# A change to a kernel

A Trainium2 kernel in Tile. Each change is traced through the code before it is run; then its result is given, and at the end why.

## The inputs

From the reference program:

~~~python
D_MODEL = 1024
BATCH = 1
SEQ = 2048
DEPTH = 1
CTX_LEN = 256
GRID_W = 64
CHUNK = 128
ROWS_PER_CHUNK = CHUNK // GRID_W
GM_HEADS = 8
GM_HEAD_DIM = 128
GM_WIDTH = GM_HEADS * GM_HEAD_DIM
SSD_HEADS = 16
SSD_HEAD_DIM = 64
SSD_WIDTH = SSD_HEADS * SSD_HEAD_DIM
SSD_STATE = 128
SSD_GROUPS = 2
SSD_HPG = SSD_HEADS // SSD_GROUPS
SSD_CONV = 5
SSD_CHUNK = 128
CONV_CH = SSD_WIDTH + 2 * SSD_GROUPS * SSD_STATE
SSD_IN_WIDTH = SSD_WIDTH + CONV_CH + 2 * SSD_HEADS
MIX_WIDTH = GM_WIDTH + SSD_WIDTH
IN_WIDTH = 2 * GM_WIDTH + SSD_IN_WIDTH
FFN_HIDDEN = -(-8 * D_MODEL // (3 * 256)) * 256
N_MOD = 6
EPS = 1e-6
kernel_name = "hybrid_gmlp_ssd_dit_block"
_first_inputs = setup_inputs
_narrow_inputs = setup_inputs
~~~

The reference program's inputs, by name, type and shape:

~~~text
x: float32 [1, 2048, 1024]
c: float32 [1, 1024]
ctx: float32 [1, 256, 1024]
c_ctx: float32 [1024]
w_ada: float32 [1, 1024, 6144]
b_ada: float32 [1, 6144]
norm1_w: float32 [1, 1024]
w_in: float32 [1, 1024, 4640]
gm_norm_w: float32 [1, 1024]
gm_ws: float32 [1, 8, 128, 128]
gm_bs: float32 [1, 8, 128]
conv_w: float32 [1, 5, 1536]
conv_b: float32 [1, 1536]
ssd_A_log: float32 [1, 2, 16]
ssd_dt_bias: float32 [1, 2, 16]
ssd_D: float32 [1, 16]
ssd_norm_w: float32 [1, 1024]
w_out: float32 [1, 2048, 1024]
norm2_w: float32 [1, 1024]
ffn_w13: float32 [1, 1024, 5632]
ffn_w2: float32 [1, 2816, 1024]
final_norm_w: float32 [1024]
~~~

## The kernel

This version passes the check below. Parts that the changes do not touch are left out, as marked.

~~~python
from contextlib import ExitStack
import concourse.bass as bass
import concourse.tile as tile
from concourse import bass_utils, mybir
from concourse._compat import with_exitstack
F32 = mybir.dt.float32
F32R = mybir.dt.float32r
I32 = mybir.dt.int32
AF = mybir.ActivationFunctionType
ALU = mybir.AluOpType
PSUM = bass.MemoryType.PSUM
P = 128
D = 1024
KT = D // P
SEQ = 2048
CTX = 256
NCH = SEQ // P
NCC = CTX // P
TB = 512
BLK = 1024
NH = 16
HD = 64
STR_P = (1, 2, 6, 5, 7, 3, 4)
# ... lines 24 to 30 stand in the diff
NREC = 2
# ... lines 32 to 38 stand in the diff
XBC_ORDER = (8, 10, 9, 11, 0, 1, 2, 3, 4, 5, 6, 7)
HID = 2816
NJ = HID // P
EPS = 1e-6
GELU_C = 0.7978845608028654
GELU_A = 0.044715
U_XBC = 0
U_U = U_XBC + 12
U_V = U_U + 8
U_Z = U_V + 8
U_O = U_Z + 8
U_F = U_O + 16
N_UNITS = U_F + 3 * NJ
V_BADA = 0
V_N1 = 48
V_N2 = 56
V_FN = 64
V_SN = 72
V_GN = 80
V_CB = 88
V_CW = 100
V_N = V_CW + 60
C_LE = 0
C_GT = 128
C_GE = 256
C_LT = 384
C_ID = 512
C_N = 640
R_X = 0
R_B = 512
R_C = 640
R_WF = 768
R_WB = 896
R_N = 1024
@with_exitstack
def kernel_body(ctx: ExitStack, tc: tile.TileContext, xT, ctxp, cc, crow, wad1, wad2, vecs, rows,
                             gmb, wall, wdt, gmw, csts, outT, dbg=None):
    nc = tc.nc
    V, S, G, PE, DMA = nc.vector, nc.scalar, nc.gpsimd, nc.tensor, nc.sync
    keep = ctx.enter_context(tc.tile_pool(name="keep", bufs=1))
    pjs = ctx.enter_context(ExitStack())
    wp = pjs.enter_context(tc.tile_pool(name="wp", bufs=NWP, side="right"))
    ws = pjs.enter_context(tc.tile_pool(name="ws", bufs=2, side="right"))
    ap_ = pjs.enter_context(tc.tile_pool(name="act", bufs=16, side="right"))
    psm = ctx.enter_context(tc.tile_pool(name="psm", bufs=4, space=PSUM))
    pss = ctx.enter_context(tc.tile_pool(name="pss", bufs=4, space=PSUM))
    mix = ctx.enter_context(ExitStack())
    xi = mix.enter_context(tc.tile_pool(name="xin", bufs=NX))
    sp = mix.enter_context(tc.tile_pool(name="sml", bufs=8))
    cst = mix.enter_context(tc.tile_pool(name="cst", bufs=1))
    tpa = mix.enter_context(tc.tile_pool(name="tmpa", bufs=NTMA))
    def tma():
        return tpa.tile([P, 520], F32, name="tma", tag="tma")
    tmp = tma
# ... lines 93 to 113 left out
    x2scr = [tc.dram_tile([P, SEQ], F32, name=f"x2scr{i}") for i in range(8)]
    ascr = [[tc.dram_tile([7, P, TB], F32, name=f"ascr{b}_{i}") for i in range(NJ // 2)] for b in range(2)]
    cscr = {(p, k): tc.dram_tile([P, TB], F32, name=f"cscr{p}_{k}") for p in STR_P[2:] for k in range(4)}
# ... lines 117 to 131 left out
    def ada_load(n):
        for _ in range(n):
            w = actt().bitcast(F32).rearrange("p a b -> p (a b)")
            DMA.dma_start(w, wad1[len(ada_w)])
            ada_w.append(w)
    def ada_mm(nb, rs):
# ... lines 138 to 140 left out
        r = tmp()
        V.tensor_scalar(out=r[0:2, :TB], in0=pr[0:2, :], scalar1=0.5, scalar2=None, op0=ALU.mult)
        rs.append(r)
# ... lines 144 to 149 left out
    def ada_rest(mk):
        sb = []
        for i in range(2):
# ... lines 153 to 156 left out
            sb.append(r)
# ... lines 158 to 175 left out
    def unit(u):
        assert order[upos[1]] == u
        upos[1] += 1
        while upos[0] < min(len(order), upos[1] + PRE):
            fifo.append(load_unit(order[upos[0]]))
            upos[0] += 1
        return fifo.pop(0)
# ... lines 183 to 190 left out
    def mm3(ps, terms, late=False):
        n = len(terms)
        if late:
            for i, (lh, ll, rh, rl) in enumerate(terms):
                PE.matmul(ps, lhsT=lh, rhs=rh, start=(i == 0), stop=False)
                PE.matmul(ps, lhsT=ll, rhs=rh, start=False, stop=False)
            for i, (lh, ll, rh, rl) in enumerate(terms):
                PE.matmul(ps, lhsT=lh, rhs=rl, start=False, stop=(i == n - 1))
            return
        for i, (lh, ll, rh, rl) in enumerate(terms):
# ... lines 201 to 203 left out
    def newton(ms, w):
# ... lines 205 to 209 left out
        for _ in range(3):
# ... lines 211 to 222 left out
    def sq_acc(acc, x, mk, eng=V):
        sq = mk()
        S.activation(sq[:, :TB], x, AF.Square)
        if acc is None:
            return sq
        eng.tensor_tensor(out=acc[:, :TB], in0=acc[:, :TB], in1=sq[:, :TB], op=ALU.add)
        return acc
    def rstd_store(acc, dst, mk):
        ps = smp()
        PE.matmul(ps, lhsT=ones, rhs=acc[:, :TB], start=True, stop=True)
        rb = rstd_of(ps, TB, mk)
        DMA.dma_start(dst, rb[0:1, :TB])
    def stats_x(tb, mk):
        acc = None
        for k in range(KT):
            t = mk()
            DMA.dma_start(t[:, :TB], xT[k * P:(k + 1) * P, tb * TB:(tb + 1) * TB])
            acc = sq_acc(acc, t[:, :TB], mk)
            yield
        yield
        rstd_store(acc, rscr[tb], mk)
# ... lines 244 to 248 left out
    def modulate(xt, rb, dst, eng, a, sh):
        xt, rb = xt[:, :TB], rb[:, :TB]
        hi, lo = dst[:, 0, :], dst[:, 1, :]
        if eng is V:
# ... lines 253 to 260 left out
    def load_h1(tb, rb):
        hs = []
        for k in range(KT):
            t = xin()
            DMA.dma_start(t[:, :TB], xT[k * P:(k + 1) * P, tb * TB:(tb + 1) * TB])
            h = actt()
            modulate(t, rb, h, (G, V)[MOD1[k]], a1[:, k, 0:1], m_sb[:, k, 0:1])
            hs.append(h)
        return hs
    def sum_sq(xs, n, eng=V):
        acc = None
        for x in xs:
            sq = tma()
            S.activation(sq[:, :n], x, AF.Square)
            if acc is not None:
                eng.tensor_tensor(out=acc[:, :n], in0=acc[:, :n], in1=sq[:, :n], op=ALU.add)
            else:
                acc = sq
        ps = smp()
        PE.matmul(ps[:, :n], lhsT=ones, rhs=acc[:, :n], start=True, stop=True)
# ... lines 281 to 285 left out
    for k in range(KT):
        t = xin()
        DMA.dma_start(t[:, :TB], xT[k * P:(k + 1) * P, 2 * TB:3 * TB])
        x2s.append(t[:, :TB])
# ... lines 290 to 293 left out
    for i in range(KT // 2):
        t = wp.tile([P, D], F32R, name="wlo", tag="wlo").bitcast(F32)
        DMA.dma_start(t[:, :2 * NX2], ctxp[i])
        xcs.append(t[:, :2 * NX2])
    x3t = [wp.tile([P, D], F32R, name="whi", tag="whi").bitcast(F32) for _ in range(4)]
    x3s = [x3t[k // 2][:, (k % 2) * TB:(k % 2 + 1) * TB] for k in range(KT)]
    def first_units():
        fifo.append(load_unit(order[upos[0]]))
        upos[0] += 1
    def load_x3():
        for k in range(KT):
            DMA.dma_start(x3s[k], xT[k * P:(k + 1) * P, 3 * TB:4 * TB])
# ... lines 306 to 351 left out
    def dt_block(c0, stat):
        nch = sum(n for n, _ in stat) // P
        dfs = []
        for n, xs in stat:
# ... lines 356 to 359 left out
            df = tmp()
            S.copy(df[0:64, :n], pd[0:64, :n])
            dfs.append((df, n))
# ... lines 363 to 381 left out
        f, b = slice(0, 16), slice(16, 32)
# ... lines 383 to 387 left out
        cs = slice(c0, c0 + nch)
# ... lines 389 to 401 left out
    def conv(raw, ch, n):
        acc = tma()
        S.activation(acc[:, :n], raw[:, 0:n], AF.Identity, scale=cw[:, ch, 0:1], bias=cw[:, ch, 5:6])
        for j in range(1, 5):
            V.scalar_tensor_tensor(out=acc[:, :n], in0=raw[:, j:j + n], scalar=cw[:, ch, j:j + 1], in1=acc[:, :n],
                                   op0=ALU.mult, op1=ALU.add)
        th = tma()
        S.activation(th[:, :n], acc[:, :n], AF.Tanh)
        V.scalar_tensor_tensor(out=acc[:, :n], in0=th[:, :n], scalar=1.0, in1=acc[:, :n], op0=ALU.add, op1=ALU.mult)
        return acc
# ... lines 412 to 421 left out
    def xbc(blk, hs, hc, tail):
        tb0 = blk * 2
        bt = {}
        def convs(ch, raws, rc):
            return (conv(rc, ch, 256) if rc is not None else None), [conv(raws[j], ch, TB) for j in range(2)]
        def finish(ch, oc, os):
            if oc is not None:
                to_tok(oc, 256, 4, ch)
                yield
            for j in range(2):
# ... lines 432 to 437 left out
                if ch >= 10:
# ... lines 439 to 442 left out
                    for c in range(4):
                        cs = slice(c * P, (c + 1) * P)
# ... lines 445 to 452 left out
        def mm_ctx(ch, u, raws, rc):
            hi, lo = u
            psc = mmp()
            cs = slice(256, 258) if ch >= 10 else slice(0, 258)
# ... lines 457 to 462 left out
        def mm_x(ch, u, raws, j, late=False):
            hi, lo = u
            ps = mmp()
            mm3(ps, [(hi[:, k * P:(k + 1) * P], lo[:, k * P:(k + 1) * P], hs[j][k][:, 0, :], hs[j][k][:, 1, :]) for k in range(KT)], late)
            S.copy(raws[j][:, 2:514], ps)
            if j == 0:
                G.tensor_copy(raws[1][:, 0:2], raws[0][:, 512:514])
                if blk == 1:
                    G.tensor_copy(halo[:, ch, :], raws[0][:, 2:4])
            else:
                G.tensor_copy(raws[0][:, 514:516], raws[1][:, 2:4])
                if blk == 1:
# ... lines 475 to 477 left out
        def bufs(ch):
            return [xin() for _ in range(2)], (tmp() if hc is not None and ch < 10 else None)
        pre = {}
        if hc is not None:
            for ch in XBC_ORDER[:NSK]:
                pre[ch] = (unit(U_XBC + ch),) + bufs(ch)
# ... lines 484 to 486 left out
        s1 = s2 = s3 = None
        for ch in XBC_ORDER:
            if s1 is not None:
                s3, s2 = s2, (s1[0],) + convs(*s1)
# ... lines 491 to 494 left out
            else:
                u = unit(U_XBC + ch)
                raws, rc = bufs(ch)
                if hc is not None:
                    mm_ctx(ch, u, raws, rc)
                else:
                    G.memset(raws[0][:, 0:2], 0.0)
                for j in range(2):
                    mm_x(ch, u, raws, j)
                    yield
                    if j == 0 and s3 is not None:
                        yield from finish(*s3)
                        s3 = None
            if s3 is not None:
                yield from finish(*s3)
                s3 = None
            s1 = (ch, raws, rc)
        next(tail)
        s1 = (s1[0],) + convs(*s1)
        yield from finish(*s2)
        next(tail, None)
        yield from finish(*s1)
    def gelu2(ps, mk):
        s = mk()
        S.activation(s[:, :TB], ps, AF.Square, scale=GELU_A ** 0.5)
        V.scalar_tensor_tensor(out=s[:, :TB], in0=s[:, :TB], scalar=1.0, in1=ps, op0=ALU.add, op1=ALU.mult)
        S.activation(s[:, :TB], s[:, :TB], AF.Tanh, scale=GELU_C)
        V.scalar_tensor_tensor(out=s[:, :TB], in0=s[:, :TB], scalar=1.0, in1=ps, op0=ALU.add, op1=ALU.mult)
        return s
    def stat_terms(hs, c, us, off):
        j, cc_ = divmod(c, 4)
        cs = slice(cc_ * P, (cc_ + 1) * P)
        r = []
        for k in range(KT):
            hi, lo = us[k // 2]
            fs = slice((k % 2) * TB, (k % 2 + 1) * TB)
            r.append((hs[j][k][:, 0, cs], hs[j][k][:, 1, cs], hi[:, fs], lo[:, fs]))
        return r
    def proj_u(blk, hs):
        for h0 in range(0, 8, 2):
            us = [unit(U_U + h0), unit(U_U + h0 + 1)]
            for j in range(2):
                ts_ = slice((blk * 2 + j) * TB, (blk * 2 + j + 1) * TB)
                for i, (hi, lo) in enumerate(us):
                    m = tmp()
                    DMA.dma_start(m[:, :TB], mscr[h0 + i][:, ts_])
                    ps = mmp()
                    mm3(ps, [(hi[:, k * P:(k + 1) * P], lo[:, k * P:(k + 1) * P], hs[j][k][:, 0, :], hs[j][k][:, 1, :]) for k in range(KT)])
# ... lines 543 to 549 stand in the diff
            for h in range(4):
                hd = hh * 4 + h
                gw = sp.tile([P, 2, P], F32, name="gw", tag="gw", bufs=2)
                DMA.dma_start(gw[:, 0, :], gmw[:, hd * P:(hd + 1) * P])
                DMA.dma_start(gw[:, 1, :], gmb[:, hd * P:(hd + 1) * P].broadcast_to([P, P]))
                ps = smp()
                for c in range(4):
                    PE.matmul(ps[:, c * P:(c + 1) * P], lhsT=vh[c][:, h * P:(h + 1) * P], rhs=gw[:, 0, :], start=True, stop=True)
                m = tmp()
                V.scalar_tensor_tensor(out=m[:, :TB].rearrange("p (c x) -> p c x", x=P), in0=ps.rearrange("p (c x) -> p c x", x=P),
                                       scalar=vec[:, V_GN + hd:V_GN + hd + 1], in1=gw[:, 1:2, :].broadcast_to([P, 4, P]),
                                       op0=ALU.mult, op1=ALU.add)
                DMA.dma_start(mscr[hd][:, ts_], m[:, :TB])
        prev = None
        for hh in range(2):
            us = [unit(U_V + hh * 4 + i) for i in range(4)]
            for j in range(2):
                vh = []
                for c in range(4):
                    ps = mmp()
                    mm3(ps, stat_terms(hs, j * 4 + c, us, 0))
                    v = gelu2(ps, xin)
                    sq = tmp()
                    ms = sml()[:, :4]
                    for h in range(4):
                        S.activation(sq[:, h * P:(h + 1) * P], v[:, h * P:(h + 1) * P], AF.Square, accum_out=ms[:, h:h + 1])
                    V.tensor_scalar(out=ms, in0=ms, scalar1=1.0 / P, scalar2=4 * EPS, op0=ALU.mult, op1=ALU.add)
                    r = newton(ms, 4)
                    V.tensor_tensor(out=v[:, :TB].rearrange("p (a b) -> p a b", b=P), in0=v[:, :TB].rearrange("p (a b) -> p a b", b=P),
                                    in1=bc(r.rearrange("p (a o) -> p a o", o=1), P), op=ALU.mult)
# ... lines 580 to 589 stand in the diff
            for c in range(8):
                ps = mmp()
                mm3(ps, stat_terms(hs, c, us, 0))
                t = tmp()
# ... lines 594 to 600 stand in the diff
        V.tensor_tensor(out=xd[:, :TB].rearrange("p (a b) -> p a b", b=HD),
                        in0=rc[:, R_X:R_X + TB].rearrange("p (a b) -> p a b", b=HD),
                        in1=bc(ddt[:, ci, o:o + 8].rearrange("p (a o) -> p a o", o=1), HD), op=ALU.mult)
        ps = smp()
        PE.matmul(ps, lhsT=rc[:, R_B:R_B + P], rhs=xd[:, :TB], start=True, stop=True)
        return ps
    def state_step(pool, rc, g, ci, d, h):
        ps = state_in(rc, g, ci, d)
        if h is None:
            hn = pool.tile([P, TB], F32, name=f"h{d}{g}", tag=f"h{d}{g}")
            V.tensor_copy(hn, ps)
            return hn
        o = d * 16 + g * 8
        t = tma()
        V.tensor_tensor(out=t[:, :TB].rearrange("p (a b) -> p a b", b=HD), in0=h.rearrange("p (a b) -> p a b", b=HD),
                        in1=bc(tot[:, ci, o:o + 8].rearrange("p (a o) -> p a o", o=1), HD), op=ALU.mult)
        V.tensor_tensor(out=h, in0=t[:, :TB], in1=ps, op=ALU.add)
        return h
    hst = {}
    def load_rec(pool, ci, g, full):
        rc = pool.tile([P, R_N], F32, name="rec_sb", tag="rec_sb")
        w = R_N if full else R_C
        DMA.dma_start(rc[:, :w], rec[ci // 4][g][ci % 4][:, :w])
        return rc
    def ssd_ctx(rp, hp):
        for g in range(2):
            c0, c1 = load_rec(rp, 16, g, False), load_rec(rp, 17, g, False)
            for d, order in ((0, ((16, c0), (17, c1))), (1, ((17, c1), (16, c0)))):
                h = None
                for ci, rc in order:
                    h = state_step(hp, rc, g, ci, d, h)
                hst[(d, g)] = h
                yield
    def ssd_bwd(rp, hp, chunks):
        for c in chunks:
            for g in range(2):
                DMA.dma_start(hscr[c][:, g * TB:(g + 1) * TB], hst[(1, g)])
# ... lines 638 to 644 stand in the diff
        return {"rc": load_rec(rp, c, g, True)}
    def y_seg(st, c, g):
        rc = st["rc"]
        Gt = []
        for q in range(2):
            h0 = g * 8 + q * 4
            fb, bb = tma()[:, :TB], tma()[:, :TB]
            o = ((c % 4) * 32 + h0) * P
            DMA.dma_start(fb, fscr[c // 4][:, o:o + TB].broadcast_to([P, TB]))
            DMA.dma_start(bb, fscr[c // 4][:, o + 16 * P:o + 16 * P + TB].broadcast_to([P, TB]))
            A = tma()[:, :TB]
            for e in range(4):
                es = slice(e * P, (e + 1) * P)
                h = h0 + e
                S.activation(bb[:, es], bb[:, es], AF.Identity, bias=nacs[:, c, h:h + 1])
                V.scalar_tensor_tensor(out=fb[:, es], in0=fb[:, es], scalar=acs[:, c, h:h + 1], in1=bb[:, es], op0=ALU.subtract, op1=ALU.min)
                S.activation(A[:, es], rc[:, R_WF:R_WF + P], AF.Copy, scale=dt_sb[:, c, h:h + 1])
                V.scalar_tensor_tensor(out=A[:, es], in0=rc[:, R_WB:R_WB + P], scalar=dt_sb[:, c, 16 + h:17 + h], in1=A[:, es], op0=ALU.mult, op1=ALU.add)
# ... lines 663 to 669 stand in the diff
            G.tensor_tensor(out=h3(xd), in0=h3(rc[:, R_X:R_X + TB]), in1=hv(ddt[:, c, g * 8:g * 8 + 8]), op=ALU.mult)
            st["xd"] = xd
# ... lines 672 to 678 stand in the diff
        py, pf, pb = smp(), smp(), smp()
        PE.matmul(pf, lhsT=rc[:, R_C:R_C + P], rhs=h, start=True, stop=True)
        PE.matmul(pb, lhsT=rc[:, R_C:R_C + P], rhs=hb, start=True, stop=True)
        for e in range(8):
            PE.matmul(py[:, e * HD:(e + 1) * HD], lhsT=Gt[e // 4][:, (e % 4) * P:(e % 4 + 1) * P],
                      rhs=rc[:, R_X + e * HD:R_X + (e + 1) * HD], start=True, stop=True)
# ... lines 685 to 691 stand in the diff
            G.tensor_tensor(out=h3(h), in0=h3(h), in1=hv(tot[:, c, g * 8:g * 8 + 8]), op=ALU.mult)
            V.tensor_tensor(out=h, in0=h, in1=pS, op=ALU.add)
        V.tensor_tensor(out=ya, in0=ya, in1=yb, op=ALU.add)
# ... lines 695 to 713 stand in the diff
            for i in range(4):
                PE.transpose(out=ps[:, i * P:(i + 1) * P], in_=ys[g][:, i * P:(i + 1) * P], identity=ident)
            t = tma()[:, :TB]
# ... lines 717 to 723 stand in the diff
        st[0] = y_load(rp, *its[0])
        yield from y_seg(st[0], *its[0])
        st[1] = y_load(rp, *its[1])
        ys, ms, norm, store = [], None, None, None
        for i, (c, g) in enumerate(its):
            if i + 1 < len(its):
                yield from y_seg(st[i + 1], *its[i + 1])
            if norm is not None:
                yield from y_norm(*norm[:2])
                norm, store = None, (norm[0], norm[2])
            if g == 0:
                ys, ms = [], sml()[:, :2]
            y = yield from y_out(st.pop(i), c, g, ms)
            ys.append(y)
            if i + 2 < len(its):
                st[i + 2] = y_load(rp, *its[i + 2])
            if store is not None and g == 0:
                yield from y_store(*store)
                store = None
            if g == 1:
                norm = (ys, ms, c)
        yield from y_norm(*norm[:2])
        yield from y_store(norm[0], norm[2])
    def load_mix(tb, half):
        hj = []
        for k in range(KT):
            t = xin()
            if half == 0:
                DMA.dma_start(t[:, :TB], gmscr[k][:, tb * TB:(tb + 1) * TB])
                sn = 0.5
            else:
                DMA.dma_start(t[:, :TB], sscr[tb][k * P:(k + 1) * P, :])
                sn = vec[:, V_SN + k:V_SN + k + 1]
            a = actt()
            S.activation(a[:, 0, :], t[:, :TB], AF.Copy, scale=sn)
            V.scalar_tensor_tensor(out=a[:, 1, :], in0=t[:, :TB], scalar=sn, in1=a[:, 0, :].bitcast(F32), op0=ALU.mult, op1=ALU.subtract)
            hj.append(a)
        return hj
# ... lines 762 to 767 stand in the diff
                ts_ = slice((blk * 2 + j) * TB, (blk * 2 + j + 1) * TB)
                for i, (hi, lo) in enumerate(us):
# ... lines 770 to 801 stand in the diff
        done = set()
        while len(done) < len(live):
            for i, l in enumerate(live):
                if i in done:
                    continue
                l[2] += l[1] if main[0] is not None else 1
                while l[2] >= 1:
                    l[2] -= 1
                    try:
                        next(l[0])
                    except StopIteration:
                        done.add(i)
                        break
    def chain(*gens):
        for g in gens:
            yield from g
    cctx = ExitStack()
    cp = cctx.enter_context(tc.tile_pool(name="ctxp", bufs=1))
    hcp = [cp.tile([P, 2, 2, NX2], F32R, name=f"hc{k}") for k in range(KT // 2)]
    hc = [hcp[k // 2][:, k % 2, :, :] for k in range(KT)]
    hs = [[], []]
    def put(x, dst, n, a, sh):
        S.activation(dst[:, 0, n], x, AF.Identity, scale=a, bias=sh)
        G.tensor_scalar(out=x, in0=x, scalar1=a, scalar2=sh, op0=ALU.mult, op1=ALU.add)
        V.tensor_tensor(out=dst[:, 1, n], in0=x, in1=dst[:, 0, n].bitcast(F32), op=ALU.subtract)
    for k in range(KT):
        h = actt()
        put(x2s[k], h, slice(0, TB), a1[:, k, 0:1], m_sb[:, k, 0:1])
        hs[0].append(h)
    for i, t in enumerate(xcs):
        ks = slice(2 * i, 2 * i + 2)
        t3 = t.rearrange("p (a b) -> p a b", a=2)
        for k in range(2):
            V.scalar_tensor_tensor(out=t3[:, k, 0:CTX], in0=t3[:, k, 0:CTX], scalar=a1[:, 2 * i + k, 1:2], in1=rbc[:, 0:CTX], op0=ALU.mult, op1=ALU.mult)
            V.tensor_scalar(out=t3[:, k, 0:CTX], in0=t3[:, k, 0:CTX], scalar1=m_sb[:, 2 * i + k, 1:2], scalar2=None, op0=ALU.add)
        V.tensor_tensor(out=t3[:, :, CTX:NX2], in0=t3[:, :, CTX:NX2],
                        in1=rbc[:, CTX:NX2].rearrange("p (o b) -> p o b", o=1).broadcast_to([P, 2, 2]), op=ALU.mult)
        V.tensor_tensor(out=t3[:, :, CTX:NX2], in0=t3[:, :, CTX:NX2], in1=bc(a1[:, ks, 0:1], 2), op=ALU.mult)
        V.tensor_tensor(out=t3[:, :, CTX:NX2], in0=t3[:, :, CTX:NX2], in1=bc(m_sb[:, ks, 0:1], 2), op=ALU.add)
        S.copy(hcp[i][:, :, 0, :], t3)
        V.tensor_tensor(out=hcp[i][:, :, 1, :], in0=t3, in1=hcp[i][:, :, 0, :].bitcast(F32), op=ALU.subtract)
    rb3 = sum_sq(x3s, TB, G)
    for k in range(KT):
        h = actt()
        V.tensor_tensor(out=x3s[k], in0=x3s[k], in1=rb3[:, :TB], op=ALU.mult)
        put(x3s[k], h, slice(0, TB), a1[:, k, 0:1], m_sb[:, k, 0:1])
        hs[1].append(h)
    def stat(hs_):
        return [(TB, [(h[:, 0, :], h[:, 1, :]) for h in hj]) for hj in hs_]
    for _ in xbc(1, hs, hc, dt_block(8, stat(hs) + [(CTX, [(h[:, 0, 0:CTX], h[:, 1, 0:CTX]) for h in hc])])):
        pass
    cctx.close()
    rp = mix.enter_context(tc.tile_pool(name="recp", bufs=NREC))
    hp = mix.enter_context(tc.tile_pool(name="hp", bufs=1))
    LEAD = 8
    h0 = []
    run((chain(proj_v(1, hs), proj_u(1, hs), early(proj_z(1, hs), 16, LEAD, lambda: [load_h1(j, load_rb(rscr[j], tmp)) for j in range(2)], h0)), 1),
        (chain(ssd_ctx(rp, hp), ssd_bwd(rp, hp, range(15, 7, -1)), stats_x(0, tma), stats_x(1, tma), ada_rest(tma)), 1.4))
    hs = h0
# ... lines 861 to 877 stand in the diff
        return t2a.tile([P, TB], F32, name="t2", tag="t2")
    def x2t(n):
        return t2() if n >= NT2B else late[0].tile([P, TB], F32, name="x2t", tag="x2t")
    def w4():
        return w4p.tile([P, D], F32, name="w4", tag="w4")
    def hl4():
        return hlw.tile([P, D], F32R, name="hl4", tag="hl4")
    def split(x, hi, lo, eng=V):
        S.copy(hi, x)
        eng.tensor_tensor(out=lo, in0=x, in1=hi.bitcast(F32), op=ALU.subtract)
    def sub(o, a, b, eng):
        eng.tensor_tensor(out=o, in0=a, in1=b, op=ALU.subtract)
    def add(o, a, b, eng):
        eng.tensor_tensor(out=o, in0=a, in1=b, op=ALU.add)
    A0, A1 = slice(0, TB), slice(TB, D)
    hl = {}
    def hl_tiles(ps):
        for p in ps:
            pool = hla if p in STR_P[:2] else hlb
            for k in range(4):
                hl[p, k] = pool.tile([P, 2, TB], F32R, name=f"hl{p}_{k}", tag=f"hl{p}_{k}")
    def prep_hl(blk, ps):
        rb = []
        for j in range(2):
            r = t2()
            DMA.dma_start(r, r2scr[blk * 2 + j].broadcast_to([P, TB]))
            rb.append(r)
        for k in range(4):
            h = {}
            for q in (0, 1):
                for j in range(2):
                    kk = k + 4 * q
                    x = t2()
                    DMA.dma_start(x, x2scr[kk][:, (blk * 2 + j) * TB:(blk * 2 + j + 1) * TB])
                    V.scalar_tensor_tensor(out=x, in0=x, scalar=a2[:, kk:kk + 1], in1=rb[j], op0=ALU.mult, op1=ALU.mult)
                    S.activation(x, x, AF.Identity, bias=m_sb[:, 24 + kk, 0:1])
                    h[q, j] = x
            def put2(p, x):
                if p in ps:
                    t = hl[p, k]
                    split(x, t[:, 0, :], t[:, 1, :])
                else:
                    DMA.dma_start(cscr[p, k], x)
# ... lines 921 to 937 left out
    def hl_back(p):
        xs = []
        for k in range(4):
            x = t2()
            DMA.dma_start(x, cscr[p, k])
            xs.append(x)
# ... lines 944 to 975 left out
    def f1_prep(raw):
        out = {}
        for _ in f1_parts(raw, out):
            pass
        return out
    def f1_mm(ps, w, hl, p, first):
        hi, lo = w[p]
        for k in range(4):
            ms_ = slice(k * P, (k + 1) * P)
# ... lines 985 to 988 left out
    def w2_sums(i):
# ... lines 990 to 992 left out
        s1, s2, s4 = t2(), t2(), t2()
        add(s1, a[:, A1], b[:, A1], G)
        sub(s2, s1, a[:, A0], G)
        sub(s4, b[:, A0], s2, G)
        sub(a[:, A1], a[:, A0], a[:, A1], G)
        for q, s in ((5, s1), (6, s2), (3, s4), (7, a[:, A1])):
            DMA.dma_start(wscr[i][WQ[q]], s)
    def ffn1(blk, raws, first=None):
        ws_ = {0: first or f1_prep(raws.pop(0))}
        st = {}
        act = {}
        def stage_x(t):
            s = st[t] = {"A": mmp(), "B": smp()}
            f1_mm(s["A"], ws_[t], hl, 1, True)
            s["s1"] = t2()
            S.copy(s["s1"], s["A"])
            f1_mm(s["B"], ws_[t], hl, 2, True)
            add(s["s1"], s["B"], s["s1"], V)
        def stage_y(t):
            s = st[t]
            s["C"] = smp()
            f1_mm(s["A"], ws_[t], hl, 6, False)
            s["u2"] = t2()
            S.copy(s["u2"], s["A"])
            f1_mm(s["C"], ws_[t], hl, 5, True)
            s["c22"] = t2()
            S.copy(s["c22"], s["C"])
            f1_mm(s["A"], ws_[t], hl, 7, False)
            add(s["c22"], s["A"], s["c22"], V)
            S.activation(s["c22"], s["c22"], AF.Silu)
        def stage_z(t):
            s = st.pop(t)
            f1_mm(s["C"], ws_[t], hl, 3, False)
            add(s["u2"], s["C"], s["u2"], V)
            V.tensor_tensor(out=s["u2"], in0=s["u2"], in1=s["c22"], op=ALU.mult)
            f1_mm(s["A"], ws_.pop(t), hl, 4, False)
            S.activation(s["c22"], s["A"], AF.Silu)
            V.tensor_tensor(out=s["s1"], in0=s["s1"], in1=s["c22"], op=ALU.mult)
            act[t] = (s["s1"], s["u2"])
            if t % 2:
                (b11, b12), (b21, b22) = act.pop(t - 1), act.pop(t)
                t1, tt = t2(), t2()
                sub(t1, b12, b11, V)
                sub(tt, b22, t1, V)
                sub(b12, b22, b12, V)
                t4 = t2()
                sub(t4, b21, tt, V)
                for q, x in ((1, b11), (2, b21), (6, tt), (5, t1), (7, b12), (3, b22), (4, t4)):
                    DMA.dma_start(ascr[blk][t // 2][AQ[q]], x)
        for t in range(NJ + 1):
            if t + 2 < NJ:
                raws[t + 2] = f1_load(t + 2)
            if t + 1 < NJ:
                ws_[t + 1] = f1_prep(raws.pop(t + 1))
            if t < NJ:
                stage_x(t)
            if t > 0:
# ... lines 1050 to 1057 stand in the diff
        NK = NJ // 2
        steps = [(p, i) for p in STR_P for i in range(NK)]
        raw, rdy = {}, {}
        bank = {}
        x2 = {}
        def load(n):
            p, i = steps[n]
            w = raw[n] = w4()
            DMA.dma_start(w[:, A0], ascr[blk][i][AQ[p]])
            if p in WQ:
                src_ = wscr[i][WQ[p]]
            else:
                hh, c = {1: (2 * i, A0), 2: (2 * i + 1, A0), 4: (2 * i + 1, A1)}[p]
                src_ = wall[U_F + 3 * hh + 2][:, c]
            DMA.dma_start(w[:, A1], src_)
        def prep(n):
            w = raw.pop(n)
            hi, lo = hl4(), hl4()
            split(w, hi, lo)
            rdy[n] = (hi, lo)
        def upd(p, m):
            j, mo = {1: (0, 0), 2: (0, 0), 6: (1, 0), 3: (1, 0), 5: (1, 4), 7: (1, 4), 4: (0, 4)}[p]
            if (j, mo + m) not in x2:
                x = x2[j, mo + m] = x2t(len(x2))
                DMA.dma_start(x, x2scr[mo + m][:, (blk * 2 + j) * TB:(blk * 2 + j + 1) * TB])
            x = x2[j, mo + m]
            V.scalar_tensor_tensor(out=x, in0=bank[p][m], scalar=m_sb[:, 40 + mo + m, 0:1], in1=x, op0=ALU.mult, op1=ALU.add)
        acc = [None, None]
        LD, PP = 4, 2
        for n in range(LD):
            load(n)
        for n in range(PP):
            prep(n)
        for n, (p, i) in enumerate(steps):
            if n + LD < len(steps):
                load(n + LD)
            if n + PP < len(steps):
                prep(n + PP)
            if i == 0:
                bank[p] = bank[1] if p in (6, 7, 4) else bank[5] if p == 3 else [mmp() if p == 1 else smp() for _ in range(4)]
            hi, lo = rdy.pop(n)
            fst, lst, cont = i == 0 and p in (1, 2, 5), i == NK - 1, p not in (1, 2, 5)
            for m in range(4):
                ms_ = slice(TB + m * P, TB + (m + 1) * P)
# ... lines 1102 to 1104 left out
            if i == NK - 1:
                for m in range(4):
                    upd(p, m)
                    j, mm = {2: (0, m), 7: (1, 4 + m), 3: (1, m), 4: (0, 4 + m)}.get(p, (None, None))
                    if j is not None:
                        acc[j] = sq_acc(acc[j], x2[j, mm], t2, (G, V)[j] if p != 4 else V)
                if p == 3:
                    final(blk, 1, x2, acc[1])
                if p == 4:
                    final(blk, 0, x2, acc[0])
            next(side, None)
        for _ in side:
            pass
    def final(blk, j, x2, acc):
        ts_ = slice((blk * 2 + j) * TB, (blk * 2 + j + 1) * TB)
        ps = smp()
        PE.matmul(ps, lhsT=ones, rhs=acc[:, :TB], start=True, stop=True)
        rb = rstd_of(ps, TB, t2)
        for k in range(KT):
            x = x2[j, k]
            V.scalar_tensor_tensor(out=x, in0=x, scalar=vec[:, V_FN + k:V_FN + k + 1], in1=rb[:, :TB], op0=ALU.mult, op1=ALU.mult)
            DMA.dma_start(outT[k * P:(k + 1) * P, ts_], x)
    def slow(g, skip, every):
        for _ in range(skip):
            yield
        for _ in g:
            for _ in range(every):
                yield
    box = []
# ... lines 1134 to 1143 left out
    run((out_half(1, 1, s1, t2, box, acc1), 1), (border(), 1))
    pjs.close()
    hlw = ctx.enter_context(tc.tile_pool(name="hlw", bufs=NHL, reuse_waits="tile", side="right"))
    hlb = ctx.enter_context(tc.tile_pool(name="hlb", bufs=1, reuse_waits="tile", side="right"))
    late.append(ctx.enter_context(tc.tile_pool(name="t2b", bufs=NT2B, reuse_waits="tile", side="right")))
    w0 = {}
    parts = f1_parts(raws.pop(0), w0)
    hl_tiles(STR_P[2:])
    next(parts)
    back[5] = hl_back(5)
    next(parts)
# ... lines 1155 to 1157 left out
    next(parts)
    back[3] = hl_back(3)
    hl_split(7, back[7])
    next(parts, None)
# ... lines 1162 to 1173 left out
def _layout(inputs):
# ... lines 1175 to 1206 left out
    out = {
        "xT": g["x"][0].T,
        "ctxp": np.concatenate([g["ctx"][0].T, g["x"][0].T[:, BLK - 2:BLK]], axis=1).reshape(4, 2, P, CTX + 2).transpose(0, 2, 1, 3).reshape(4, P, 2 * (CTX + 2)),
# ... lines 1210 to 1217 left out
def kernel(**inputs):
    import numpy as _np
    import concourse.bacc as _bacc
    from concourse.bass_utils import run_bass_kernel_spmd as _run
# ... lines 1222 to 1224 left out
    for name, a in lay.items():
        arrays[f"in_{name}_dram"] = a
        args.append(nc.dram_tensor(f"in_{name}_dram", a.shape, mybir.dt.from_np(a.dtype), kind="ExternalInput").ap())
    args.append(nc.dram_tensor("out_0_dram", (D, SEQ), F32, kind="ExternalOutput").ap())
# ... lines 1229 to 1232 left out
~~~

## The check

Each version is built for the chip and then run in the instruction-level simulator with its race detector on. The run must end, and the outputs must be finite and agree with the reference within bounds. A version can fail by a data race, a semaphore race, a deadlock, NaN or inf, wrong values, a read of memory that it has not written, or a refusal by the build. The simulator fills memory that was never written with NaN and refuses most reads of bytes that still belong to an earlier tile. Tile gives a tile its slot at its first write; tiles of one tag take their slots in the order in which the code first writes them, while other ready work may be reordered; a deadlock over slots is found when the kernel is built. The race detector takes semaphore waits and drains, with what follows from them, as order. Queue order serves between TensorE's matmuls and transposes, except in the row-tile case below; on another engine it does not order a compute instruction's write after an earlier compute instruction's read, whatever the distance. It also counts as data races, when nothing orders them, two engines on one PSUM bank and 32-partition quadrant, reads included; two matmuls from different row tiles of one tiling mode into one bank and quadrant; and two Pool instructions in which different Q7 cores both read or both write the same 16 partitions, the cores being counted from each operand's start partition. A wait on an engine's compute instruction covers its earlier compute instructions. Most reads of SBUF or PSUM bytes last written under another tensor's name are refused, padding included.

## Change 1, to the kernel above

~~~diff
--- before.py
+++ after.py
@@ -24,7 +24,7 @@
 AQ = {p: i for i, p in enumerate(STR_P)}
 WQ = {6: 0, 5: 1, 7: 2, 3: 3}
 NT2A = 14
-NT2B = 3
+NT2B = 2
 NW4 = 5
 NHL = 9
 NTMA = 14
@@ -32,7 +32,10 @@
 NX = 8
 PRE = 3
 NWP = 6
-SIDE = 2.74
+SHARE = 1.15
+W_MM = 5.4
+W_Z, W_V, W_U, W_O, W_MIX = 1.4, 5.8, 2.8, 1.45, 11.4
+W_ST, W_SEG, W_Y1, W_Y2, W_Y3, W_NORM, W_TR = (0.85, 2.1), (0, 3.2), (2.9, 1.4), (0.85, 3.0), (0, 0.7), (0, 3.7), (1.0, 0)
 ADA0 = 4
 NSK = 2
 MOD1 = (1, 0, 1, 1, 0, 1, 1, 1)
@@ -543,7 +546,7 @@
                     t = gelu2(ps, tmp)
                     V.tensor_tensor(out=t[:, :TB], in0=t[:, :TB], in1=m[:, :TB], op=ALU.mult)
                     DMA.dma_start(gmscr[h0 + i][:, ts_], t[:, :TB])
-                    yield
+                    yield W_MM, W_U
     def proj_v(blk, hs):
         def mixing(hh, j, vh):
             ts_ = slice((blk * 2 + j) * TB, (blk * 2 + j + 1) * TB)
@@ -580,10 +583,11 @@
                     vh.append(v)
                     if c == 1 and prev is not None:
                         mixing(*prev)
-                    yield
+                    yield W_MM, W_V
                 prev = (hh, j, vh)
         mixing(*prev)
-        yield
+        yield 0, 0
+    zdone = [0]
     def proj_z(blk, hs):
         for g in range(2):
             us = [unit(U_Z + g * 4 + i) for i in range(4)]
@@ -594,7 +598,8 @@
                 S.activation(t[:, :TB], ps, AF.Tanh, scale=0.5)
                 V.scalar_tensor_tensor(out=t[:, :TB], in0=t[:, :TB], scalar=1.0, in1=ps, op0=ALU.add, op1=ALU.mult)
                 DMA.dma_start(zscr[blk * 8 + c][:, g * TB:(g + 1) * TB], t[:, :TB])
-                yield
+                zdone[0] += 1 - blk
+                yield W_MM, W_Z
     def state_in(rc, g, ci, d):
         xd = tma()
         o = d * 16 + g * 8
@@ -638,7 +643,7 @@
                 if c > 0:
                     rc = load_rec(rp, c, g, False)
                     hst[(1, g)] = state_step(hp, rc, g, c, 1, hst[(1, g)])
-                yield
+                yield W_ST
     h3 = lambda t: t.rearrange("p (a b) -> p a b", b=HD)
     hv = lambda ap: bc(ap.rearrange("p (a o) -> p a o", o=1), HD)
     def y_load(rp, c, g):
@@ -663,7 +668,7 @@
             S.activation(fb, fb, AF.Exp)
             G.tensor_tensor(out=A, in0=A, in1=fb, op=ALU.mult)
             Gt.append(A)
-            yield
+            yield W_SEG
         st["G"] = Gt
         if c < NCH - 1:
             xd = tma()[:, :TB]
@@ -672,7 +677,7 @@
         hb = tma()[:, :TB]
         DMA.dma_start(hb, hscr[c][:, g * TB:(g + 1) * TB])
         st["hb"] = hb
-        yield
+        yield 0, 0
     def y_out(st, c, g, ms):
         rc, Gt, hb = st["rc"], st["G"], st["hb"]
         h = hst[(0, g)]
@@ -685,7 +690,7 @@
         ya, yb = tma()[:, :TB], hb
         V.tensor_tensor(out=h3(ya), in0=h3(pf), in1=hv(eac[:, c, g * 8:g * 8 + 8]), op=ALU.mult)
         V.tensor_tensor(out=h3(yb), in0=h3(pb), in1=hv(eac[:, c, 16 + g * 8:16 + g * 8 + 8]), op=ALU.mult)
-        yield
+        yield W_Y1
         if c < NCH - 1:
             pS = smp()
             PE.matmul(pS, lhsT=rc[:, R_B:R_B + P], rhs=st["xd"], start=True, stop=True)
@@ -695,19 +700,21 @@
         V.tensor_tensor(out=ya, in0=ya, in1=py, op=ALU.add)
         G.tensor_tensor(out=h3(yb), in0=h3(rc[:, R_X:R_X + TB]), in1=hv(row[:, 64 + g * 8:64 + g * 8 + 8]), op=ALU.mult)
         V.tensor_tensor(out=ya, in0=ya, in1=yb, op=ALU.add)
-        yield
+        yield W_Y2
+        while zdone[0] < min(g * 8 + c + 1, g * 8 + 8):
+            yield None
         zt = tma()[:, :TB]
         DMA.dma_start(zt, zscr[c][:, g * TB:(g + 1) * TB])
         V.tensor_tensor(out=ya, in0=ya, in1=zt, op=ALU.mult)
         S.activation(zt, ya, AF.Square, accum_out=ms[:, g:g + 1])
-        yield
+        yield W_Y3
         return ya
     def y_norm(ys, ms):
         V.tensor_scalar(out=ms, in0=ms, scalar1=1.0 / TB, scalar2=4 * EPS, op0=ALU.mult, op1=ALU.add)
         r = newton(ms, 2)
         for g in range(2):
             S.activation(ys[g], ys[g], AF.Copy, scale=r[:, g:g + 1])
-        yield
+        yield W_NORM
     def y_store(ys, c):
         for g in range(2):
             ps = smp()
@@ -717,7 +724,9 @@
             S.copy(t, ps)
             DMA.dma_start(sscr[c // 4][g * TB:(g + 1) * TB, (c % 4) * P:(c % 4 + 1) * P].rearrange("(i p) t -> p i t", p=P),
                           t.rearrange("p (i t) -> p i t", t=P))
-            yield
+            yield W_TR
+        stored[0] = c + 1
+    stored = [0]
     def ssd_y(rp):
         its = [(c, g) for c in range(NCH) for g in range(2)]
         st = {}
@@ -762,6 +771,14 @@
     def out_half(blk, half, hs, tmp=tma, last=None, last_acc=None):
         acc = [None, None]
         pend = None
+        nxt = []
+        def fetch(m, j):
+            t = tmp()
+            ts_ = slice((blk * 2 + j) * TB, (blk * 2 + j + 1) * TB)
+            DMA.dma_start(t[:, :TB], xT[m * P:(m + 1) * P, ts_] if half == 0 else x2scr[m][:, ts_])
+            nxt.append(t)
+        todo = [(m0 + i, j) for m0 in range(0, 8, 2) for j in range(2) for i in range(2)]
+        fetch(*todo.pop(0))
         for m0 in range(0, 8, 2):
             us = [unit(U_O + half * 8 + m0), unit(U_O + half * 8 + m0 + 1)]
             for j in range(2):
@@ -770,32 +787,47 @@
                     m = m0 + i
                     ps = mmp()
                     mm3(ps, [(hi[:, k * P:(k + 1) * P], lo[:, k * P:(k + 1) * P], hs[j][k][:, 0, :], hs[j][k][:, 1, :]) for k in range(KT)])
-                    t = tmp()
-                    DMA.dma_start(t[:, :TB], xT[m * P:(m + 1) * P, ts_] if half == 0 else x2scr[m][:, ts_])
+                    t = nxt.pop(0)
+                    if todo:
+                        fetch(*todo.pop(0))
                     V.scalar_tensor_tensor(out=t[:, :TB], in0=ps, scalar=m_sb[:, 16 + m, 0:1], in1=t[:, :TB], op0=ALU.mult, op1=ALU.add)
                     DMA.dma_start(x2scr[m][:, ts_], t[:, :TB])
                     if pend is not None:
                         rstd_store(*pend)
                         pend = None
                     if half == 1:
-                        acc[j] = sq_acc(acc[j], t[:, :TB], last_acc if last_acc and j == 1 and m == 0 else tmp)
+                        acc[j] = sq_acc(acc[j], t[:, :TB], last_acc if last_acc and m == 0 else tmp)
                         if m == 7:
                             pend = (acc[j], r2scr[blk * 2 + j], tmp)
-                            if j == 1:
-                                if last is None:
-                                    rstd_store(*pend)
-                                else:
-                                    last.append(pend)
+                            if last is not None:
+                                last.append(pend)
                                 pend = None
-                    yield
-    def early(gen, total, lead, fn, box):
-        for i in range(total):
+                            elif j == 1:
+                                rstd_store(*pend)
+                                pend = None
+                    yield W_MM, W_O
+    def early(gen, total, lead, fn, box, need=0):
+        for i, w in enumerate(gen):
             if i == total - lead:
+                yield need
                 box.extend(fn())
-            if next(gen, 0) is StopIteration:
-                break
-            yield
-        yield from gen
+                yield (0, W_MIX)
+            yield w
+    def paced(main, side, share):
+        pe = dve = 0.0
+        for w in main:
+            if isinstance(w, int):
+                while stored[0] < w:
+                    next(side)
+                continue
+            pe, dve = pe + w[0], dve + w[1]
+            while dve < share * pe:
+                w = next(side, None)
+                if w is None:
+                    break
+                pe, dve = pe + w[0], dve + w[1]
+        for _ in side:
+            pass
     def run(*gens):
         live = [[g, r, 0.0] for g, r in gens]
         main = live[0]
@@ -861,17 +893,17 @@
     for _ in xbc(0, hs, None, dt_block(0, stat(hs))):
         pass
     m1, m0, s0, s1, h2 = [], [], [], [], []
-    run((chain(proj_z(0, hs), proj_v(0, hs), early(proj_u(0, hs), 16, 6, lambda: [load_mix(2, 0), load_mix(3, 0)], m1),
-               early(out_half(1, 0, m1), 16, 4, lambda: [load_mix(0, 0), load_mix(1, 0)], m0),
-               early(out_half(0, 0, m0), 16, 4, lambda: [load_mix(0, 1), load_mix(1, 1)], s0),
-               early(out_half(0, 1, s0), 16, 2, lambda: [load_mix(2, 1), load_mix(3, 1)], s1)), 1),
-        (chain(ssd_bwd(rp, hp, range(7, -1, -1)), ssd_y(rp)), SIDE))
+    paced(chain(proj_z(0, hs), proj_v(0, hs), early(proj_u(0, hs), 16, 6, lambda: [load_mix(2, 0), load_mix(3, 0)], m1),
+                early(out_half(1, 0, m1), 16, 4, lambda: [load_mix(0, 0), load_mix(1, 0)], m0),
+                early(out_half(0, 0, m0), 16, 4, lambda: [load_mix(0, 1), load_mix(1, 1)], s0, 8),
+                early(out_half(0, 1, s0), 16, 2, lambda: [load_mix(2, 1), load_mix(3, 1)], s1, 16)),
+          chain(ssd_bwd(rp, hp, range(7, -1, -1)), ssd_y(rp)), SHARE)
     mix.close()
     t2a = ctx.enter_context(tc.tile_pool(name="t2a", bufs=NT2A, reuse_waits="tile"))
     hla = ctx.enter_context(tc.tile_pool(name="hla", bufs=1, reuse_waits="tile"))
     w4p = ctx.enter_context(tc.tile_pool(name="w4p", bufs=NW4, reuse_waits="tile"))
     late = []
-    accp = ctx.enter_context(tc.tile_pool(name="accp", bufs=1, reuse_waits="tile"))
+    accp = ctx.enter_context(tc.tile_pool(name="accp", bufs=2, reuse_waits="tile"))
     def acc1():
         return accp.tile([P, TB], F32, name="acc1", tag="acc1")
     def t2():
@@ -1050,8 +1082,10 @@
                 stage_z(t - 1)
             if t < NJ:
                 stage_y(t)
-            if blk == 0 and t == 0:
-                rstd_store(*box.pop())
+            if box and t == 1:
+                for b in box:
+                    rstd_store(*b)
+                box.clear()
             if blk == 0 and t % 2 == 1:
                 w2_sums(t // 2)
     def ffn2(blk, side):
~~~

### Trace

**Step 1. Hunks in order.**
- `NT2B` goes 3 to 2 (t2b slots, `x2t`). `SIDE` becomes weights.
- `proj_u`, `proj_v`, `proj_z` and the ssd generators yield (pe, dve) pairs; `proj_z` counts `zdone`.
- `y_out` yields None until `zdone` suffices, then reads `zscr`. `y_store` sets `stored`.
- `out_half` fetches `t` one trip ahead (tag tma or t2); both m==0 accumulators use `last_acc`; the `last` list takes both pends.
- `early` runs `fn` after step total-lead and yields `need`. `paced` replaces `run` for the block-0 phase.
- `accp` gets 2 slots. `ffn1` stores the box at t == 1.

**Step 2. Names and yield shapes.** The long weight line has seven names and seven tuples; `W_Z, W_V, W_U, W_O, W_MIX` has five of each. `yield 0, 0` is a tuple, so `isinstance(w, int)` catches only `need`. `run` discards yielded values, so the phase-1 and out_half(1,1) runs accept them. `stored` and `zdone` are lists in the enclosing scope, bound before any generator runs.

**Step 3. Can `next(side)` in `paced` raise StopIteration?** `stored[0] = c + 1` runs after the last `yield W_TR`. For c = 15 the same resume that sets 16 also ends `ssd_y`. If the `while stored[0] < w: next(side)` loop made that resume, the build would die. So it matters whether the side is exhausted earlier, through `next(side, None)`.

Main before need = 16: 94 steps, pe 94*5.4 = 507.6, times 1.15 = 583.7. Main dve: z 22.4, v 92.8, u 44.8, out 46*1.45 = 66.7, mixes 3*11.4 = 34.2, in all 260.9. The side must supply a net 322.8.

Side dve: 16*2.1 = 33.6, plus 32*(6.4+5.1) = 368, plus 16*3.7 = 59.2, in all 460.8. Side pe: 13.6 + 32*3.75 + 32 = 165.6, times 1.15 = 190.4. Net available is 270.4.

270.4 is below 322.8. At the start of out_half(0,1) the main net is 496.8 - 240.6 = 256.2, growing 4.76 a step, so the side ends around step 3 or 4, well before i = 14. `stored` is then 16 and the unsafe loop is not entered.

**Step 4. need = 8.** At i = 12 of out_half(0,0): pe 76*5.4*1.15 = 472.0, dve 223.4, net 248.6 of 270.4. The side is in its last chunks, and `stored` is above 8. `load_mix(0, 1)` and `load_mix(1, 1)` read `sscr[0]` and `sscr[1]`, chunks 0 to 7, all emitted earlier.

**Step 5. zdone.** `proj_z` runs g outer and c inner, so z(c, g) of block 0 is emission g*8+c+1, matching `min(g * 8 + c + 1, g * 8 + 8)`. For c >= 8 the bound is 8 or 16, and those rows were written by proj_z(1) in phase 1, which adds 0. Item (0,1) needs 9. A None makes the `while` break; the next main step resumes the side. After 16 z steps no wait remains, so the closing `for _ in side` cannot spin. Every `zscr` read follows its write in code.

**Step 6. early's shift by one.** Previously `fn` ran before step total-lead, now after it. In phase 1 load_h1 comes slightly later, which gives stats_x more side steps (40 side yields through both stats_x, against about 57 granted by then). In the last phase the actt tiles of load_mix wait for matmuls of the steps that remain; these do not depend on load_mix. out_half is lazy, so its box is filled before its first `next`.

**Step 7. fetch.** `todo` has 16 pairs in the order m0, j, i, the same as the loops. One is fetched at the start and 15 in trips; in the last trip `if todo` is false. For half 1 the read of `x2scr[m]` follows the write by the half-0 generator of that block; the fetched region differs from the one being written in the same trip. The inner `ts_` is local to `fetch`.

**Step 8. tma slots, 14.** Side peak awaiting later code: st[i] 4 (two A, xd, hb), y_seg(i+1) q1 with earlier A 1 and fb, bb, A 3, previous ys 2: 10. After the segment 4+4+2 = 10. Main adds in half 0: t and next t, 2, giving 12. In proj_u m and s also give 12. In proj_v sq or m gives 11.

In out_half(0,1) acc[0] and acc[1] join, with t, next t and sq: up to 5. Would 10 + 5 exceed 14? By step 3 the side stands in chunk 15, its last items: `xd` is skipped under `if c < NCH - 1`, there is no item 32, and live side tiles are fewer than 10. Also the two A tiles are released by matmuls into `py` that need no tma slot. No slot cycle is formed.

**Step 9. accp and box.** For out_half(1,1), `last_acc and m == 0` gives one tile for j = 0 and one for j = 1, fitting bufs=2. The later `sq` come from t2. At m == 7 both pends are appended. In t2, acc[0] leaves and the prefetched t enters, so the held count is equal.

`ffn1` at t == 1 stores both and clears the box; r2scr[2] and r2scr[3] are block 1. The calls of `prep_hl(1, ...)` are in left-out lines; the former store of j = 1 was also inside ffn1, one trip earlier. For out_half(0,1) `last` is None: j = 0 is stored in the next trip, j = 1 at once, so r2scr[0] and r2scr[1] are written there.

**Step 10. ffn1 banks.** At t == 1 the smp tile C of trip 1 is pending and B is released by the s1 add. One rstd bank at a time fits 4. t2 holds s1, u2, c22 and act[0], 5 of 14, leaving room for rstd temporaries.

**Step 11. x2t with 2.** Two x2 tiles sit in t2b, the rest in t2. Through p = 3 the live x2 count is 12 (p 1: 4, 6: 8, 5: 12), so 10 in t2, plus two accs and one sq: 13 of 14. `final(blk, 1, ...)` frees acc[1] after its matmul, leaving 11 and three for rstd_of, whose body is left out. It then frees eight x2 before p = 4 makes four more. The ffn2 side generator's t2 tiles are in left-out lines; this is the narrowest place. Space: t2b shrinks by the 2 KiB that accp gains.

**Step 12. Weighing.** No operand form or engine changes; DRAM and slot order is tracked by the framework. The riskiest new access is the `sscr` read after need = 16, closed by `while stored[0] < w`, with the side already exhausted by the count in step 3. What remains is a t2 slot deadlock from the tenth resident x2 tile, possible but not shown by printed lines. The forecast is a pass.

Verdict before the run: it passes the check (chance of passing: 77 in 100).

### Result

The version passed the check. It also gave the right result on a Trainium2 chip.

## Why change 1 passed

A near version produced NaN or inf:

~~~text
NonfiniteError: zscr0_117 has 65536 nan elements, 100%
~~~

From that version to this one:

~~~diff
--- before.py
+++ after.py
@@ -588,4 +588,5 @@
         mixing(*prev)
         yield 0, 0
+    zdone = [0]
     def proj_z(blk, hs):
         for g in range(2):
@@ -598,4 +599,5 @@
                 V.scalar_tensor_tensor(out=t[:, :TB], in0=t[:, :TB], scalar=1.0, in1=ps, op0=ALU.add, op1=ALU.mult)
                 DMA.dma_start(zscr[blk * 8 + c][:, g * TB:(g + 1) * TB], t[:, :TB])
+                zdone[0] += 1 - blk
                 yield W_MM, W_Z
     def state_in(rc, g, ci, d):
@@ -700,4 +702,6 @@
         V.tensor_tensor(out=ya, in0=ya, in1=yb, op=ALU.add)
         yield W_Y2
+        while zdone[0] < min(g * 8 + c + 1, g * 8 + 8):
+            yield None
         zt = tma()[:, :TB]
         DMA.dma_start(zt, zscr[c][:, g * TB:(g + 1) * TB])
~~~

The easiest place to break is the handover of `zscr` between two generators whose code order is now set by weights. Dependencies follow traced order, so a read emitted before its write gets unwritten bytes.

Counting net debt (1.15 of pe minus dve) by hand: each `proj_z` step adds 5.4*1.15 - 1.4 = 4.81. The side gathers 17.96 in `ssd_bwd`, 12.8 in the first two segments, about 0.09 + 0.7 in the output of (0, 0), 6.4 in the next segment, and about 0.09 to `W_Y2` of (0, 1): about 38.03. After eight main steps the target is 38.48, so the side goes on to the read of `zscr[0]`, half g = 1, which is emission 9.

`while zdone[0] < min(g * 8 + c + 1, g * 8 + 8):` holds it there with 8 against 9. The near version lacks that line, the counter and its increment. Its message names `zscr0` with 65536 NaN, 100%, which equals one 128 by 512 slice; that this is the g = 1 half is likely, as the message names no slice. The NaN fill of unwritten memory is the check's rule; the ordering fault comes from the code.

The trace in hindsight. Step 5 decided it: emission g*8+c+1 matches the guard's bound. It did not work out that the guard really bites, by one emission. Step 12 therefore named the wrong access as the riskiest: by the counts of steps 3 and 4 neither `stored` wait is entered, while the `zscr` guard is needed.

Step 8 is false in "the side stands in chunk 15, its last items": from the start of (15, 0) only about 10.8 net remain, while about 11.6 remain when out_half(0,1) begins (14.2 by the main net, which the side overshoots). So the output of (14, 1), with its `xd`, is still to come, and is emitted in the first trip.

Step 11 left `rstd_of` and the side generator's t2 use open, as their lines are left out; step 9 likewise left the `prep_hl` calls. The pass settles the t2 slot doubt for this build. The counts of steps 3 and 4 hold when recounted.

To carry over. When interleaving of generators is re-timed by weights, find for each separately written slice of each scratch tile the first read's place by summing the weights, and check that a guard in the code counts the writes emitted before it.
